# A change to a kernel

A Trainium2 kernel in Tile for eight cores. Each change is traced through the code before it is run; then its result is given, and at the end why.

## The inputs

From the reference program:

~~~python
D_MODEL = 1024
BATCH = 1
SEQ = 1024
DEPTH = 1
N_HEADS_A = 4
HEAD_QK = 64
HEAD_V = 2 * HEAD_QK
ATTN_WIDTH = N_HEADS_A * HEAD_V
Q_BLOCK = 128
CONV_WIDTH = 512
CONV_KERNEL = 31
Q_COLS = N_HEADS_A * 2 * HEAD_QK
K_COLS = N_HEADS_A * 2 * HEAD_QK
V_COLS = ATTN_WIDTH
GLU_COLS = 2 * CONV_WIDTH
GATE_COLS = 2 * D_MODEL
IN_COLS = Q_COLS + K_COLS + V_COLS + GLU_COLS + GATE_COLS
D_FF = ((8 * D_MODEL + 3 * 256 - 1) // (3 * 256)) * 256
N_BUCKETS = 32
MAX_EXACT = 16
MAX_DISTANCE = 128
EPS = 1e-6
NEG_INF = -1e30
kernel_name = 'hybrid_diffattn_conformer_adaln_block'
_first_inputs = setup_float32
_narrow_inputs = setup_float32
~~~

The reference program's inputs, by name, type and shape, before any split over the cores:

~~~text
x: bfloat16 [1, 1024, 1024]
c: bfloat16 [1, 1024]
w_ada: bfloat16 [1, 1024, 6144]
b_ada: bfloat16 [1, 6144]
norm1_g: bfloat16 [1, 1024]
norm2_g: bfloat16 [1, 1024]
final_g: bfloat16 [1024]
w_in: bfloat16 [1, 1024, 4608]
lambda_q1: bfloat16 [1, 64]
lambda_k1: bfloat16 [1, 64]
lambda_q2: bfloat16 [1, 64]
lambda_k2: bfloat16 [1, 64]
rel_bias: bfloat16 [32, 4]
attn_sub_g: bfloat16 [1, 128]
w_o_attn: bfloat16 [1, 512, 1024]
conv_w: bfloat16 [1, 31, 512]
conv_b: bfloat16 [1, 512]
conv_ln_g: bfloat16 [1, 512]
conv_ln_b: bfloat16 [1, 512]
w_o_conv: bfloat16 [1, 512, 1024]
b_o_conv: bfloat16 [1, 1024]
w_out: bfloat16 [1, 1024, 1024]
w_ffn_in: bfloat16 [1, 1024, 5632]
w_ffn_out: bfloat16 [1, 2816, 1024]
~~~

## The kernel

This version passes the check below. Lines that stand in the diff are not repeated here, as marked.

~~~python
import math
import ml_dtypes
import numpy as np
import concourse.bass as bass
from concourse import mybir
BF = mybir.dt.bfloat16
F32 = mybir.dt.float32
HF = mybir.dt.float16
ACT = mybir.ActivationFunctionType
OP = mybir.AluOpType
EPS = 1e-6
GROUPS = [list(range(8))]
WIN = 1152
def input_shard_spec():
    return {}
def _onehot():
    i = np.arange(2048)
    d = 1023 - i
    n = np.maximum(d, 0)
    nf = np.maximum(n, 1).astype(np.float32)
    large = 16 + (np.log(nf / np.float32(16)) / np.float32(math.log(8.0)) * np.float32(16)).astype(np.int32)
    large = np.minimum(large, 31)
    b = np.where(n < 16, n, large)
    b = np.where(d < 0, 32, b)
    oh = np.zeros((33, 2048), np.float32)
    oh[b, i] = 1.0
    return oh.astype(ml_dtypes.bfloat16)
def kernel(tc, ins, outs):
    nc = tc.nc
    out = outs[0]
# ... lines 31 to 46 stand in the diff
        tc.psum_pool(name="pss", bufs=2) as ps2,
    ):
        def mm():
# ... lines 50 to 164 stand in the diff
                T.matmul(ps[:, j:j + 1], src_row[0:1, (j0 + j) * 128:(j0 + j + 1) * 128], one, start=True, stop=True)
            V.tensor_copy(dst[:], ps[:, 0:n])
        ac1 = cp.tile([128, 16], F32, name="ac1")
# ... lines 168 to 243 stand in the diff
            for ci in range(2):
# ... lines 245 to 371 stand in the diff
                dt_ = half * 4 + j
                T.matmul(pc[:, j * 128:(j + 1) * 128], boc[:, dt_ * 128:(dt_ + 1) * 128], ones_row[:], start=True, stop=False)
# ... lines 374 to 388 stand in the diff
            for k in range(8):
                T.matmul(po[:], yT[:, k, :], wo[half][:, k, :], start=(k == 0), stop=(k == 7))
            sl = slice(half * 512, half * 512 + 512)
            t1 = ap_.tile([128, 512], F32, name="t1", tag="t1")
# ... lines 393 to 413 stand in the diff
                for j in range(2):
                    for k in range(8):
                        c0 = part * 256 + j * 128
                        T.matmul(pf[:, c0:c0 + 128], wfi[i][:, k, c0:c0 + 128], h2T[:, k, :], start=(k == 0), stop=(k == 7))
            sg = ap_.tile([128, 256], F32, name="sg", tag="t2")
# ... lines 419 to 442 stand in the diff
~~~

## The check

Each version is built for the chip and then run in the instruction-level simulator with its race detector on. The run must end, and the outputs must be finite and agree with the reference within bounds. A version can fail by a data race, a semaphore race, a deadlock, NaN or inf, wrong values, a read of memory that it has not written, or a refusal by the build. The simulator fills memory that was never written with NaN and refuses most reads of bytes that still belong to an earlier tile. Tile gives a tile its slot at its first write; tiles of one tag take their slots in the order in which the code first writes them, while other ready work may be reordered; a deadlock over slots is found when the kernel is built.

## Change 1, to the kernel above

~~~diff
--- before.py
+++ after.py
@@ -31,16 +31,18 @@
     V, S, T, G, SP = nc.vector, nc.scalar, nc.tensor, nc.gpsimd, nc.sync
     eye = np.eye(128, dtype=np.float32)
     ident_d = nc.inline_tensor(eye.astype(ml_dtypes.bfloat16), name="identc")
-    flip_d = nc.inline_tensor(np.ascontiguousarray(eye[::-1]).astype(ml_dtypes.bfloat16), name="flipc")
     oh_d = nc.inline_tensor(_onehot(), name="onehotc")
+    hm_d = nc.inline_tensor(np.array([[0.0]] + [[1.0]] * 7, np.float32), name="hmaskc")
     tv_d = nc.dram_tensor("tvec", [4, WIN], BF)
     x2d = ins["x"][0]
     wada = ins["w_ada"][0].rearrange("(k p) n -> p k n", p=128)
     win = ins["w_in"][0].rearrange("(k p) n -> p k n", p=128)
+    wfi_d = ins["w_ffn_in"][0].rearrange("(k p) n -> p k n", p=128)
+    wfo_d = ins["w_ffn_out"][0].rearrange("(k p) n -> p k n", p=128)
     pid = SP.partition_id()
     with (
         tc.sbuf_pool(name="const", bufs=1) as cp,
-        tc.sbuf_pool(name="wts", bufs=8) as wp,
+        tc.sbuf_pool(name="wts", bufs=16) as wp,
         tc.sbuf_pool(name="work", bufs=1) as sp,
         tc.sbuf_pool(name="att", bufs=2) as ap_,
         tc.psum_pool(name="ps", bufs=4) as pp,
@@ -50,115 +52,147 @@
             return pp.tile([128, 512], F32, name="mm")
         def big():
             return ps2.tile([128, 1024], F32, name="big")
+        def slot(shape, dt_):
+            return wp.tile(shape, dt_, name="w", tag="w")
+        def wload(src):
+            t = slot([128, 8, 512], BF)
+            SP.dma_start(t[:], src)
+            return t
         cT = cp.tile([128, 8], BF, name="cT")
-        SP.dma_start(cT[:], ins["c"][0].rearrange("(k p) -> p k", p=128), allow_slow_non_contiguous=True)
-        wa1 = wp.tile([128, 8, 256], BF, name="w", tag="w")
+        S.dma_start(cT[:], ins["c"][0].rearrange("(k p) -> p k", p=128), allow_slow_non_contiguous=True)
+        ident = cp.tile([128, 128], BF, name="ident")
+        S.dma_start(ident[:], ident_d[:])
+        prm = cp.tile([25, 128], BF, name="prm")
+        cw = cp.tile([31, 512], BF, name="cw")
+        G.dma_start(cw[:], ins["conv_w"][0])
+        relb = cp.tile([33, 4], BF, name="relb")
+        V.memset(relb[:], -1e30)
+        G.dma_start(relb[0:32, :], ins["rel_bias"][:, :])
+        for r0, nme, n in ((0, "norm1_g", 8), (8, "norm2_g", 8), (16, "conv_ln_g", 4), (20, "conv_ln_b", 4), (24, "attn_sub_g", 1)):
+            G.dma_start(prm[r0:r0 + n, :], ins[nme][0].rearrange("(k p) -> k p", p=128))
+        wa1 = slot([128, 8, 256], BF)
         SP.dma_start(wa1[:], wada[:, :, bass.ds(pid * 256, 256)])
+        b1 = cp.tile([1, 768], BF, name="b1")
+        SP.dma_start(b1[:, 0:256], ins["b_ada"][0:1, bass.ds(pid * 256, 256)])
         xs = sp.tile([128, 1024], BF, name="xs")
         SP.dma_start(xs[:], x2d[bass.ds(pid * 128, 128), :])
-        xh = sp.tile([32, 1024], BF, name="xh")
+        xh = sp.tile([32, 1024], BF, name="xh", tag="yT")
         SP.dma_start(xh[:], x2d[bass.ds(((pid + 7) % 8) * 128 + 96, 32), :])
-        b1 = cp.tile([1, 768], BF, name="b1")
-        ident = cp.tile([128, 128], BF, name="ident")
-        flip = cp.tile([128, 128], BF, name="flip")
-        S.dma_start(ident[:], ident_d[:])
-        identh = cp.tile([128, 128], HF, name="identh")
-        V.tensor_copy(identh[:], ident[:])
-        S.dma_start(flip[:], flip_d[:])
-        oh = sp.tile([33, WIN], BF, name="oh", tag="oh")
+        oh = sp.tile([33, WIN], BF, name="oh", tag="G12")
         SP.dma_start(oh[:], oh_d[:, bass.ds((7 - pid) * 128, WIN)])
-        SP.dma_start(b1[:, 0:256], ins["b_ada"][0:1, bass.ds(pid * 256, 256)])
+        hmask = cp.tile([128, 1], F32, name="hmask")
+        SP.dma_start(hmask[:], hm_d[bass.ds(pid, 1), :].partition_broadcast(128))
         SP.dma_start(b1[:, 256:768], ins["b_ada"][0:1, bass.ds(pid * 512 + 2048, 512)])
-        def wload(src):
-            t = wp.tile([128, 8, 512], BF, name="w", tag="w")
-            SP.dma_start(t[:], src)
-            return t
         wk = wload(win[:, :, 512:1024])
         wv = wload(win[:, :, 1024:1536])
         wq = wload(win[:, :, 0:512])
+        wug = wload(win[:, :, 2048:2560])
+        wul = wload(win[:, :, 1536:2048])
         wa2 = wload(wada[:, :, bass.ds(pid * 512 + 2048, 512)])
-        wul = wload(win[:, :, 1536:2048])
-        wug = wload(win[:, :, 2048:2560])
-        wg = [wload(win[:, :, 2560 + 512 * i:3072 + 512 * i]) for i in range(4)]
-        def col(name, n, src):
-            t = cp.tile([128, n], BF, name=name)
-            G.dma_start(t[:], src.rearrange("(k p) -> p k", p=128), allow_slow_non_contiguous=True)
-            return t
-        g1c = col("g1c", 8, ins["norm1_g"][0])
-        g2c = col("g2c", 8, ins["norm2_g"][0])
-        lngc = col("lngc", 4, ins["conv_ln_g"][0])
-        lnbc = col("lnbc", 4, ins["conv_ln_b"][0])
-        cbc = col("cbc", 4, ins["conv_b"][0])
-        sgc = col("sgc", 1, ins["attn_sub_g"][0])
-        relb = cp.tile([33, 4], BF, name="relb")
-        V.memset(relb[:], -1e30)
-        G.dma_start(relb[0:32, :], ins["rel_bias"][:, :])
-        cw = cp.tile([31, 512], BF, name="cw")
-        G.dma_start(cw[:], ins["conv_w"][0])
+        cbr = cp.tile([1, 512], BF, name="cbr")
+        G.dma_start(cbr[:], ins["conv_b"][:, :])
         boc = cp.tile([1, 1024], BF, name="boc")
         G.dma_start(boc[:], ins["b_o_conv"][:, :])
-        lam4 = cp.tile([128, 4, 64], BF, name="lam4")
+        lam4 = cp.tile([1, 4, 64], BF, name="lam4")
         for i, nme in enumerate(["lambda_q1", "lambda_k1", "lambda_q2", "lambda_k2"]):
-            G.dma_start(lam4[:, i, :], ins[nme][0:1, :].partition_broadcast(128) if hasattr(ins[nme][0:1, :], "partition_broadcast") else bass.AP(ins[nme], 0, [[0, 128], [1, 64]]))
-        fgb = cp.tile([128, 1024], BF, name="fgb")
-        G.dma_start(fgb[:], bass.AP(ins["final_g"], 0, [[0, 128], [1, 1024]]))
-        mhalf = cp.tile([128, 1], F32, name="mhalf")
+            G.dma_start(lam4[:, i, :], ins[nme][0:1, :])
+        mhalf = cp.tile([128, 4], F32, name="mhalf")
         V.memset(mhalf[:], -0.5)
-        one128 = cp.tile([128, 1], F32, name="one128")
-        V.memset(one128[:], 1.0)
         one11 = cp.tile([1, 1], F32, name="one11")
         V.memset(one11[:], 1.0)
+        ones_f = cp.tile([1, 128], F32, name="ones_f")
+        V.memset(ones_f[:], 1.0)
         ones_row = cp.tile([1, 128], BF, name="ones_row")
         V.memset(ones_row[:], 1.0)
-        ones128 = cp.tile([128, 128], BF, name="ones128")
-        V.memset(ones128[:], 1.0 / 128)
-        ones512 = cp.tile([128, 128], BF, name="ones512")
-        V.memset(ones512[:], 1.0 / 512)
-        epst = cp.tile([128, 1], F32, name="epst")
-        V.memset(epst[:], EPS)
-        def rstd(dst, src, tmp, eps=None):
-            S.activation(tmp, src, ACT.Ln, bias=epst[0:src.shape[0], :] if eps is None else eps)
-            S.activation(dst, tmp, ACT.Exp, scale=-0.5)
-        def sigmul(dst, e, v):
-            V.tensor_scalar(e, e, 1.0, None, OP.add)
-            V.reciprocal(e, e)
-            V.tensor_tensor(dst, v, e, OP.mult)
+        ss = sp.tile([128, 2], F32, name="ss")
+        V.memset(ss[:], 1.0)
         warm = cp.tile([128, 1], F32, name="warm")
-        rstd(warm[:], one128[:], warm[:])
-        tcc = cp.tile([128, 8], F32, name="tcc")
-        S.activation(tcc[:], cT[:], ACT.Exp, scale=-1.0)
+        S.activation(warm[:], mhalf[:, 0:1], ACT.Tanh)
+        def rsq(t, n):
+            G.tensor_tensor(t, t, mhalf[0:t.shape[0], 0:n], OP.pow)
+        th = cp.tile([128, 8], F32, name="th")
+        S.activation(th[:], cT[:], ACT.Tanh, scale=0.5)
         cact = cp.tile([128, 8], HF, name="cact")
-        sigmul(cact[:], tcc[:], cT[:])
+        V.scalar_tensor_tensor(cact[:], th[:], 1.0, cT[:], OP.add, OP.mult)
+        identh = cp.tile([128, 128], HF, name="identh")
+        V.tensor_copy(identh[:], ident[:])
         rows = sp.tile([1, 256], F32, name="rows")
         rows2 = sp.tile([1, 512], BF, name="rows2")
-        all1 = sp.tile([1, 8, 256], F32, name="all1", tag="tgt")
-        all2 = sp.tile([1, 8, 512], BF, name="all2")
-        def ada_part(w, n, off, dst, rows):
+        all1 = slot([1, 8, 256], F32)
+        all2 = slot([1, 8, 512], BF)
+        def ada_mm(w, n, off, rows):
             ps = mm()
             for k in range(8):
                 T.matmul(ps[0:1, 0:n], cact[:, k:k + 1], w[:, k, 0:n], start=(k == 0), stop=(k == 7))
-            V.tensor_tensor(rows[:], ps[0:1, 0:n], b1[:, off:off + n], OP.add)
+            V.scalar_tensor_tensor(rows[:], ps[0:1, 0:n], 0.5, b1[:, off:off + n], OP.mult, OP.add)
+        def bcast(dst, src, n=1):
             with tc.collective(replica_groups=GROUPS, shared_outs=[dst[:]], sems=1) as cc:
-                inc = cc.remote_dma_broadcast_einops(dst[:], rows[:], remote_sem=cc.sems[0], repeat="R p f -> S p R f")
+                inc = cc.remote_dma_broadcast_einops(dst[:], src[:], remote_sem=cc.sems[0], repeat="R p f -> S p R f")
                 cc.wait_inc(cc.sems[0], inc, acquire=[dst[:]])
-        ada_part(wa1, 256, 0, all1, rows)
-        ss = sp.tile([128, 2], F32, name="ss")
         sqj = sp.tile([128, 1024], BF, name="sqj")
         S.activation(sqj[:], xs[:], ACT.Square, scale=1.0 / 32, accum_out=ss[:, 0:1])
         S.activation(sqj[0:32, :], xh[:], ACT.Square, scale=1.0 / 32, accum_out=ss[0:32, 1:2])
-        rs1 = sp.tile([128, 2], F32, name="rs1")
-        rstd(rs1[:, 0:1], ss[:, 0:1], ss[:, 0:1])
-        rstd(rs1[0:32, 1:2], ss[0:32, 1:2], ss[0:32, 1:2])
-        xn = sp.tile([128, 1024], HF, name="xn", tag="xn")
-        V.tensor_scalar(xn[:], xs[:], rs1[:, 0:1], None, OP.mult)
-        xhn = sp.tile([32, 1024], HF, name="xhn")
-        V.tensor_scalar(xhn[:], xh[:], rs1[0:32, 1:2], None, OP.mult)
-        pst = pp.tile([128, 8, 128], HF, name="mm", tag="mm")
-        psh = pp.tile([128, 8, 32], HF, name="mm", tag="mm")
+        V.tensor_scalar(ss[:], ss[:], EPS, None, OP.add)
+        ada_mm(wa1, 256, 0, rows)
+        rsq(ss[:], 2)
+        bcast(all1, rows)
+        dgx = sp.tile([128, 128], HF, name="dgx", tag="dgx")
+        V.tensor_scalar(dgx[:], ident[:], ss[:, 0:1], None, OP.mult)
+        dgh = sp.tile([32, 32], HF, name="dgh")
+        V.tensor_scalar(dgh[:], ident[0:32, 0:32], ss[0:32, 1:2], None, OP.mult)
+        pprm = pp.tile([128, 25], BF, name="mm", tag="mm")
+        T.transpose(pprm[:], prm[:], ident[0:25, 0:25])
+        pcol = cp.tile([128, 25], F32, name="pcol")
+        V.tensor_copy(pcol[:], pprm[:])
+        g1c, g2c = pcol[:, 0:8], pcol[:, 8:16]
+        lnc = cp.tile([128, 8], F32, name="lnc")
+        V.tensor_scalar(lnc[:], pcol[:, 16:24], 0.5, None, OP.mult)
+        sg8 = cp.tile([128, 1], F32, name="sg8")
+        V.tensor_scalar(sg8[:], pcol[:, 24:25], 0.8, None, OP.mult)
+        cwT = cp.tile([128, 4, 31], F32, name="cwT")
+        pcw = pp.tile([128, 4, 32], BF, name="mm", tag="mm")
+        for c in range(4):
+            T.transpose(pcw[:, c, 0:31], cw[:, c * 128:(c + 1) * 128], ident[0:31, 0:31])
+        V.tensor_scalar(cwT[:], pcw[:, :, 0:31], 0.5, None, OP.mult)
+        diag = [slot([128, 31, 128], BF) for c in range(4)]
+        def build_diag(c, j0, j1):
+            for j in range(j0, j1):
+                V.tensor_scalar(diag[c][:, j, :], ident[:], cwT[:, c, j:j + 1], None, OP.mult)
+        pst = [mm() for _ in range(3)]
         for k in range(8):
-            T.transpose(pst[:, k, :], xn[:, k * 128:(k + 1) * 128], identh[:])
-        for k in range(8):
-            T.transpose(psh[:, k, :], xhn[:, k * 128:(k + 1) * 128], identh[0:32, 0:32])
+            d = pst[k // 3][:, (k % 3) * 160:(k % 3) * 160 + 160]
+            T.matmul(d[:, 32:160], xs[:, k * 128:(k + 1) * 128], dgx[:], start=True, stop=True)
+            T.matmul(d[:, 0:32], xh[:, k * 128:(k + 1) * 128], dgh[:], start=True, stop=True)
+        tv = sp.tile([4, WIN], BF, name="tv", tag="x1")
+        for i in range(3):
+            pb = big()
+            T.matmul(pb[0:4, 0:384], relb[:], oh[:, i * 384:(i + 1) * 384], start=True, stop=True)
+            S.copy(tv[:, i * 384:(i + 1) * 384], pb[0:4, 0:384])
+        S.dma_start(tv_d[:, :], tv[:])
+        bt = slot([128, 4, 1024], BF)
+        S.dma_start(bt[:], bass.AP(tv_d, 127, [[-1, 128], [WIN, 4], [1, 1024]]))
+        build_diag(0, 0, 31)
+        lp = sp.tile([1, 2, 64], F32, name="lp")
+        V.tensor_tensor(lp[:, 0, :], lam4[:, 0, :], lam4[:, 1, :], OP.mult)
+        V.tensor_tensor(lp[:, 1, :], lam4[:, 2, :], lam4[:, 3, :], OP.mult)
+        ls = sp.tile([1, 2], F32, name="ls")
+        V.tensor_reduce(ls[:], lp[:], mybir.AxisListType.X, OP.add)
+        le = sp.tile([1, 2], F32, name="le")
+        S.activation(le[:], ls[:], ACT.Exp)
+        nlam = sp.tile([1, 1], F32, name="nlam")
+        V.scalar_tensor_tensor(nlam[:], le[:, 1:2], -0.2, le[:, 0:1], OP.add, OP.subtract)
+        lsr = sp.tile([1, 6], F32, name="lsr")
+        V.tensor_scalar(lsr[:, 0:1], nlam[:], -1.0, 1.0, OP.mult, OP.max)
+        V.tensor_tensor(lsr[:, 0:1], lsr[:, 0:1], nlam[:], OP.max)
+        V.reciprocal(lsr[:, 1:2], lsr[:, 0:1])
+        V.tensor_tensor(lsr[:, 2:3], nlam[:], lsr[:, 1:2], OP.mult)
+        V.tensor_scalar(lsr[:, 3:4], lsr[:, 1:2], lsr[:, 1:2], EPS, OP.mult, OP.mult)
+        V.tensor_scalar(lsr[:, 4:5], lsr[:, 1:2], 1.6304772e18, None, OP.mult)
+        V.tensor_tensor(lsr[:, 5:6], lsr[:, 4:5], lsr[:, 4:5], OP.mult)
+        pls = big()
+        T.matmul(pls[:, 0:6], ones_f[:], lsr[:], start=True, stop=True)
+        lsc = sp.tile([128, 6], F32, name="lsc")
+        V.tensor_copy(lsc[:], pls[:, 0:6])
         def to_cols(dst, src_row, j0, n, one):
             ps = mm()
             for j in range(n):
@@ -168,76 +202,40 @@
         r1 = all1[:].rearrange("p r f -> p (r f)")
         to_cols(ac1, r1, 0, 16, one11[:])
         A1 = cp.tile([128, 8], F32, name="A1")
-        V.scalar_tensor_tensor(A1[:], ac1[:, 8:16], 1.0, g1c[:], OP.add, OP.mult)
+        V.scalar_tensor_tensor(A1[:], ac1[:, 8:16], 1.0, g1c, OP.add, OP.mult)
         hT = sp.tile([128, 8, 160], HF, name="hT", tag="hT")
         for k in range(8):
+            d = pst[k // 3][:, (k % 3) * 160:(k % 3) * 160 + 160]
             if k % 2 == 0:
-                V.tensor_scalar(hT[:, k, 32:160], pst[:, k, :], A1[:, k:k + 1], ac1[:, k:k + 1], OP.mult, OP.add)
+                V.tensor_scalar(hT[:, k, :], d, A1[:, k:k + 1], ac1[:, k:k + 1], OP.mult, OP.add)
             else:
-                S.activation(hT[:, k, 32:160], pst[:, k, :], ACT.Identity, bias=ac1[:, k:k + 1], scale=A1[:, k:k + 1])
-        for k in range(8):
-            if k % 2 == 0:
-                V.tensor_scalar(hT[:, k, 0:32], psh[:, k, :], A1[:, k:k + 1], ac1[:, k:k + 1], OP.mult, OP.add)
-            else:
-                S.activation(hT[:, k, 0:32], psh[:, k, :], ACT.Identity, bias=ac1[:, k:k + 1], scale=A1[:, k:k + 1])
-        kv = sp.tile([128, 1024], HF, name="kv")
-        kva = sp.tile([128, 8, 1024], HF, name="kva", tag="kva")
+                S.activation(hT[:, k, :], d, ACT.Identity, bias=ac1[:, k:k + 1], scale=A1[:, k:k + 1])
+        kT = sp.tile([128, 512], HF, name="kT")
+        vt = sp.tile([128, 512], HF, name="vt")
+        kaa = slot([128, 8, 512], HF)
+        vaa = slot([128, 8, 512], HF)
         psk = mm()
         for h in range(4):
             for k in range(8):
                 T.matmul(psk[:, h * 128:(h + 1) * 128], wk[:, k, h * 128:(h + 1) * 128], hT[:, k, 32:160], start=(k == 0), stop=(k == 7))
-        V.tensor_copy(kv[:, 0:512], psk[:])
+        S.copy(kT[:], psk[:])
         psv = mm()
         for k in range(8):
             T.matmul(psv[:], hT[:, k, 32:160], wv[:, k, :], start=(k == 0), stop=(k == 7))
-        S.copy(kv[:, 512:1024], psv[:])
-        with tc.collective(replica_groups=GROUPS, shared_outs=[kva[:]], sems=1) as cc:
-            inc = cc.remote_dma_broadcast_einops(kva[:], kv[:], remote_sem=cc.sems[0], repeat="R p f -> S p R f")
-            cc.wait_inc(cc.sems[0], inc, acquire=[kva[:]])
-        tv = sp.tile([4, WIN], BF, name="tv", tag="tv")
-        for i in range(3):
-            pb = mm()
-            T.matmul(pb[0:4, 0:384], relb[:], oh[:, i * 384:(i + 1) * 384], start=True, stop=True)
-            V.tensor_copy(tv[:, i * 384:(i + 1) * 384], pb[0:4, 0:384])
-        G.dma_start(tv_d[:, :], tv[:])
-        bt = sp.tile([128, 4, 1024], BF, name="bt")
-        G.dma_start(bt[:], bass.AP(tv_d, 0, [[1, 128], [WIN, 4], [1, 1024]]))
-        lp = sp.tile([128, 2, 64], F32, name="lp")
-        V.tensor_tensor(lp[:, 0, :], lam4[:, 0, :], lam4[:, 1, :], OP.mult)
-        V.tensor_tensor(lp[:, 1, :], lam4[:, 2, :], lam4[:, 3, :], OP.mult)
-        ls = sp.tile([128, 2], F32, name="ls")
-        V.tensor_reduce(ls[:], lp[:], mybir.AxisListType.X, OP.add)
-        le = sp.tile([128, 2], F32, name="le")
-        S.activation(le[:], ls[:], ACT.Exp)
-        nlam = sp.tile([128, 1], F32, name="nlam")
-        V.scalar_tensor_tensor(nlam[:], le[:, 1:2], -0.2, le[:, 0:1], OP.add, OP.subtract)
-        lsc = sp.tile([128, 6], F32, name="lsc")
-        V.tensor_scalar(lsc[:, 0:1], nlam[:], -1.0, 1.0, OP.mult, OP.max)
-        V.tensor_tensor(lsc[:, 0:1], lsc[:, 0:1], nlam[:], OP.max)
-        V.reciprocal(lsc[:, 1:2], lsc[:, 0:1])
-        V.tensor_tensor(lsc[:, 2:3], nlam[:], lsc[:, 1:2], OP.mult)
-        V.tensor_scalar(lsc[:, 3:4], lsc[:, 1:2], lsc[:, 1:2], EPS, OP.mult, OP.mult)
-        V.tensor_scalar(lsc[:, 4:5], lsc[:, 1:2], 1.6304772e18, None, OP.mult)
-        V.tensor_tensor(lsc[:, 5:6], lsc[:, 4:5], lsc[:, 4:5], OP.mult)
+        S.copy(vt[:], psv[:])
+        with tc.collective(replica_groups=GROUPS, shared_outs=[kaa[:], vaa[:]], sems=2) as cc:
+            i0 = cc.remote_dma_broadcast_einops(kaa[:], kT[:], remote_sem=cc.sems[0], repeat="R p f -> S p R f")
+            i1 = cc.remote_dma_broadcast_einops(vaa[:], vt[:], remote_sem=cc.sems[1], repeat="R p f -> S p R f")
+            cc.wait_inc(cc.sems[0], i0, acquire=[kaa[:]])
+            cc.wait_inc(cc.sems[1], i1, acquire=[vaa[:]])
         qT = sp.tile([128, 512], HF, name="qT")
         psq = mm()
         for h in range(4):
             for k in range(8):
                 T.matmul(psq[:, h * 128:(h + 1) * 128], wq[:, k, h * 128:(h + 1) * 128], hT[:, k, 32:160], start=(k == 0), stop=(k == 7))
-        V.tensor_scalar(qT[:], psq[:], 0.125, None, OP.mult)
-        ada_part(wa2, 512, 256, all2, rows2)
-        cwT = cp.tile([128, 4, 31], F32, name="cwT")
-        pcw = pp.tile([128, 4, 32], BF, name="mm", tag="mm")
-        for c in range(4):
-            T.transpose(pcw[:, c, 0:31], cw[:, c * 128:(c + 1) * 128], ident[0:31, 0:31])
-        V.tensor_copy(cwT[:], pcw[:, :, 0:31])
-        diag = [sp.tile([128, 31, 128], BF, name="diag%d" % c, tag="dg%d" % c) for c in range(4)]
-        for c in range(4):
-            for j in range(31):
-                e = V if (j % 3) else G
-                e.tensor_scalar(diag[c][:, j, :], ident[:], cwT[:, c, j:j + 1], None, OP.mult)
+        S.activation(qT[:], psq[:], ACT.Identity, scale=0.125)
         u = sp.tile([128, 4, 160], BF, name="u")
-        tg = sp.tile([128, 2, 160], F32, name="tg")
+        tg = sp.tile([128, 320], F32, name="tg")
         for c2 in range(2):
             pl = mm()
             pg = mm()
@@ -245,127 +243,139 @@
                 c = c2 * 2 + ci
                 for k in range(8):
                     T.matmul(pg[:, ci * 160:ci * 160 + 160], wug[:, k, c * 128:(c + 1) * 128], hT[:, k, :], start=(k == 0), stop=(k == 7))
+            for ci in range(2):
+                c = c2 * 2 + ci
                 for k in range(8):
                     T.matmul(pl[:, ci * 160:ci * 160 + 160], wul[:, k, c * 128:(c + 1) * 128], hT[:, k, :], start=(k == 0), stop=(k == 7))
-            S.activation(tg[:].rearrange("p a b -> p (a b)"), pg[:, 0:320], ACT.Exp, scale=-1.0)
-            sigmul(u[:, c2 * 2:c2 * 2 + 2, :].rearrange("p a b -> p (a b)"), tg[:].rearrange("p a b -> p (a b)"), pl[:, 0:320])
-        hmask = cp.tile([128, 1], F32, name="hmask")
-        hm_d = nc.inline_tensor(np.array([[0.0]] + [[1.0]] * 7, np.float32), name="hmaskc")
-        SP.dma_start(hmask[:], hm_d[bass.ds(pid, 1), :].partition_broadcast(128) if hasattr(hm_d[:], "partition_broadcast") else bass.AP(hm_d, pid, [[0, 128], [1, 1]]))
-        V.tensor_scalar(u[:, :, 0:32], u[:, :, 0:32], hmask[:], None, OP.mult)
+            S.activation(tg[:], pg[:, 0:320], ACT.Tanh, scale=0.5)
+            V.scalar_tensor_tensor(u[:, c2 * 2:c2 * 2 + 2, :].rearrange("p a b -> p (a b)"), tg[:], 1.0, pl[:, 0:320], OP.add, OP.mult)
+            V.tensor_scalar(u[:, c2 * 2:c2 * 2 + 2, 0:32], u[:, c2 * 2:c2 * 2 + 2, 0:32], hmask[:], None, OP.mult)
+            if c2 == 0:
+                build_diag(1, 0, 31)
+        build_diag(2, 0, 31)
+        build_diag(3, 0, 31)
+        ada_mm(wa2, 512, 256, rows2)
         pcv = mm()
+        T.matmul(pcv[:], ones_row[:], cbr[:], start=True, stop=False)
         for c in range(4):
             for j in range(31):
-                T.matmul(pcv[:, c * 128:(c + 1) * 128], diag[c][:, j, :], u[:, c, j + 2:j + 130], start=(j == 0), stop=(j == 30))
-        uc = sp.tile([128, 4, 128], BF, name="uc")
-        for c in range(4):
-            S.activation(uc[:, c, :], pcv[:, c * 128:(c + 1) * 128], ACT.Identity, bias=cbc[:, c:c + 1])
-        pmu = mm()
-        for c in range(4):
-            T.matmul(pmu[:, 0:128], ones512[:], uc[:, c, :], start=(c == 0), stop=(c == 3))
-        ud = sp.tile([128, 4, 128], F32, name="ud", tag="ud")
-        V.tensor_tensor(ud[:], uc[:], pmu[:, None, 0:128].broadcast_to([128, 4, 128]), OP.subtract)
-        usq = sp.tile([128, 4, 128], BF, name="usq")
-        S.activation(usq[:], ud[:], ACT.Square)
-        pvar = mm()
-        for c in range(4):
-            T.matmul(pvar[:, 0:128], ones512[:], usq[:, c, :], start=(c == 0), stop=(c == 3))
-        rsu = sp.tile([128, 128], F32, name="rsu")
-        rstd(rsu[:], pvar[:, 0:128], rsu[:])
-        V.tensor_tensor(ud[:], ud[:], rsu[:, None, :].broadcast_to([128, 4, 128]), OP.mult)
-        uz = sp.tile([128, 4, 128], F32, name="uz", tag="uz")
-        for c in range(4):
-            G.tensor_scalar(uz[:, c, :], ud[:, c, :], lngc[:, c:c + 1], lnbc[:, c:c + 1], OP.mult, OP.add)
-        ut = sp.tile([128, 4, 128], F32, name="ut", tag="ut")
-        S.activation(ut[:], uz[:], ACT.Exp, scale=-1.0)
+                T.matmul(pcv[:, c * 128:(c + 1) * 128], u[:, c, j + 2:j + 130], diag[c][:, j, :], start=False, stop=(j == 30))
+        bst = sp.tile([128, 6], F32, name="bst")
+        V.bn_stats(bst[:], pcv[:])
+        mv = sp.tile([128, 2], F32, name="mv")
+        V.bn_aggr(mv[:], bst[:])
+        rsu = sp.tile([128, 1], F32, name="rsu")
+        V.tensor_scalar(rsu[:], mv[:, 1:2], EPS, None, OP.add)
+        rsq(rsu[:], 1)
+        ucn = sp.tile([128, 512], HF, name="ucn", tag="ucn")
+        V.tensor_scalar(ucn[:], pcv[:], mv[:, 0:1], rsu[:], OP.subtract, OP.mult)
+        bcast(all2, rows2)
         us = sp.tile([128, 4, 128], BF, name="us")
-        sigmul(us[:].rearrange("p a b -> p (a b)"), ut[:].rearrange("p a b -> p (a b)"), uz[:].rearrange("p a b -> p (a b)"))
-        an = sp.tile([128, 512], BF, name="an")
-        pa = None
-        aTs = sp.tile([128, 512], F32, name="aTs")
-        kvv = kva[:]
-        for h in range(4):
-            es, dg = [], []
-            for m in range(2):
-                pS = big()
-                for q in range(2):
-                    T.matmul(pS[:, q * 512:(q + 1) * 512], flip[:], bt[:, h, q * 512:(q + 1) * 512], start=True, stop=False)
-                    T.matmul(pS[:, q * 512:(q + 1) * 512], qT[m * 64:(m + 1) * 64, h * 128:(h + 1) * 128],
-                             kvv[m * 64:(m + 1) * 64, q * 4:(q + 1) * 4, h * 128:(h + 1) * 128], start=False, stop=True)
-                mx = ap_.tile([128, 1], F32, name="mx", tag="mx")
-                V.tensor_reduce(mx[:], pS[:], mybir.AxisListType.X, OP.max, negate=True)
-                e = ap_.tile([128, 1024], HF, name="e", tag="e%d" % m)
-                sm = ap_.tile([128, 1], F32, name="sm", tag="sm")
-                S.activation(e[:], pS[:], ACT.Exp, bias=mx[:], accum_out=sm[:])
-                rc = ap_.tile([128, 1], F32, name="rc", tag="rc")
-                V.reciprocal(rc[:], sm[:])
-                d = ap_.tile([128, 128], HF, name="d", tag="d%d" % m)
-                if m == 0:
-                    V.tensor_scalar(d[:], ident[:], rc[:], lsc[:, 1:2], OP.mult, OP.mult)
-                else:
-                    V.tensor_scalar(d[:], ident[:], rc[:], lsc[:, 2:3], OP.mult, OP.mult)
-                es.append(e)
-                dg.append(d)
-            pav = mm()
-            for half in range(2):
-                pw = mm()
-                for b in range(4):
-                    blk = half * 4 + b
-                    for m in range(2):
-                        T.matmul(pw[:, b * 128:(b + 1) * 128], es[m][:, blk * 128:(blk + 1) * 128], dg[m][:], start=(m == 0), stop=(m == 1))
-                wT = ap_.tile([128, 512], HF, name="wT", tag="wT")
-                V.tensor_copy(wT[:], pw[:])
-                for b in range(4):
-                    blk = half * 4 + b
-                    T.matmul(pav[:, 0:128], kvv[:, blk, 512 + h * 128:512 + (h + 1) * 128], wT[:, b * 128:(b + 1) * 128], start=(blk == 0), stop=(blk == 7))
-            S.copy(aTs[:, h * 128:(h + 1) * 128], pav[:, 0:128])
-        tgt = sp.tile([128, 16, 128], F32, name="tgt", tag="tgt")
-        for i in range(4):
-            pg = mm()
-            for j in range(4):
-                for k in range(8):
-                    T.matmul(pg[:, j * 128:(j + 1) * 128], wg[i][:, k, j * 128:(j + 1) * 128], hT[:, k, 32:160], start=(k == 0), stop=(k == 7))
-            S.activation(tgt[:, i * 4:(i + 1) * 4, :].rearrange("p a b -> p (a b)"), pg[:], ACT.Exp, scale=-1.0)
-        woa = wp.tile([128, 4, 1024], BF, name="w", tag="w")
+        def conv_tail():
+            put = pp.tile([128, 4, 128], HF, name="mm", tag="mm")
+            for c in range(4):
+                T.transpose(put[:, c, :], ucn[:, c * 128:(c + 1) * 128], identh[:])
+            ut = ap_.tile([128, 512], F32, name="ut", tag="t1")
+            uz = ap_.tile([128, 512], F32, name="uz", tag="t2")
+            for c in range(4):
+                S.activation(ut[:, c * 128:(c + 1) * 128], put[:, c, :], ACT.Tanh, scale=lnc[:, c:c + 1], bias=lnc[:, 4 + c:5 + c])
+                V.tensor_scalar(uz[:, c * 128:(c + 1) * 128], put[:, c, :], lnc[:, c:c + 1], lnc[:, 4 + c:5 + c], OP.mult, OP.add)
+            V.scalar_tensor_tensor(us[:].rearrange("p a b -> p (a b)"), ut[:], 1.0, uz[:], OP.add, OP.mult)
+        wg = [wload(win[:, :, 2560 + 512 * i:3072 + 512 * i]) for i in range(4)]
+        woc = slot([128, 4, 1024], BF)
+        SP.dma_start(woc[:], ins["w_o_conv"][0].rearrange("(k p) n -> p k n", p=128))
+        woa = slot([128, 4, 1024], BF)
         SP.dma_start(woa[:], ins["w_o_attn"][0].rearrange("(k p) n -> p k n", p=128))
-        woc = wp.tile([128, 4, 1024], BF, name="w", tag="w")
-        SP.dma_start(woc[:], ins["w_o_conv"][0].rearrange("(k p) n -> p k n", p=128))
         wo = [wload(ins["w_out"][0].rearrange("(k p) n -> p k n", p=128)[:, :, 512 * i:512 * (i + 1)]) for i in range(2)]
-        wfi_d = ins["w_ffn_in"][0].rearrange("(k p) n -> p k n", p=128)
-        wfo_d = ins["w_ffn_out"][0].rearrange("(k p) n -> p k n", p=128)
         wfi = []
         for i in range(11):
-            t = wp.tile([128, 8, 512], BF, name="w", tag="w")
+            t = slot([128, 8, 512], BF)
             SP.dma_start(t[:, :, 0:256], wfi_d[:, :, 256 * i:256 * (i + 1)])
             SP.dma_start(t[:, :, 256:512], wfi_d[:, :, 2816 + 256 * i:2816 + 256 * (i + 1)])
             wfi.append(t)
         wfo = []
         for i in range(6):
             n = 4 if i < 5 else 2
-            t = wp.tile([128, 4, 1024], BF, name="w", tag="w")
+            t = slot([128, 4, 1024], BF)
             SP.dma_start(t[:, 0:n, :], wfo_d[:, 4 * i:4 * i + n, :])
             wfo.append(t)
+        fgb = cp.tile([128, 1024], BF, name="fgb")
+        SP.dma_start(fgb[:], bass.AP(ins["final_g"], 0, [[0, 128], [1, 1024]]))
+        es, dg = {}, {}
+        pav = mm()
+        ssa = sp.tile([128, 4], F32, name="ssa")
+        tgt = sp.tile([128, 16, 128], HF, name="tgt")
+        def scores(h):
+            for m in range(2):
+                pS = big()
+                for q in range(2):
+                    T.matmul(pS[:, q * 512:(q + 1) * 512], qT[m * 64:(m + 1) * 64, h * 128:(h + 1) * 128],
+                             kaa[m * 64:(m + 1) * 64, q * 4:(q + 1) * 4, h * 128:(h + 1) * 128], start=True, stop=True)
+                sb = ap_.tile([128, 1024], F32, name="sb", tag="sb")
+                mx = ap_.tile([128, 1], F32, name="mx", tag="mx")
+                V.tensor_tensor_reduce(sb[:], pS[:], bt[:, h, :], 1.0, -3e38, OP.add, OP.max, mx[:])
+                V.tensor_scalar(mx[:], mx[:], -1.0, None, OP.mult)
+                e = ap_.tile([128, 1024], HF, name="e", tag="e%d" % m)
+                sm = ap_.tile([128, 1], F32, name="sm", tag="sm")
+                S.activation(e[:], sb[:], ACT.Exp, bias=mx[:], accum_out=sm[:])
+                V.reciprocal(sm[:], sm[:])
+                d = ap_.tile([128, 128], HF, name="d", tag="d%d" % m)
+                V.tensor_scalar(d[:], ident[:], sm[:], lsc[:, 1 + m:2 + m], OP.mult, OP.mult)
+                es[h, m], dg[h, m] = e, d
+        def values(h):
+            for half in range(2):
+                pw = mm()
+                for b in range(4):
+                    blk = half * 4 + b
+                    for m in range(2):
+                        T.matmul(pw[:, b * 128:(b + 1) * 128], es[h, m][:, blk * 128:(blk + 1) * 128], dg[h, m][:], start=(m == 0), stop=(m == 1))
+                wT = ap_.tile([128, 512], HF, name="wT", tag="wT")
+                if half == 0:
+                    V.tensor_copy(wT[:], pw[:])
+                else:
+                    S.copy(wT[:], pw[:])
+                for b in range(4):
+                    blk = half * 4 + b
+                    T.matmul(pav[:, h * 128:(h + 1) * 128], wT[:, b * 128:(b + 1) * 128], vaa[:, blk, h * 128:(h + 1) * 128], start=(blk == 0), stop=(blk == 7))
+            S.activation(sqj[:, 0:128], pav[:, h * 128:(h + 1) * 128], ACT.Square, scale=128 ** -0.5, accum_out=ssa[:, h:h + 1])
+        def gate(i):
+            pg = mm()
+            for j in range(4):
+                for k in range(8):
+                    T.matmul(pg[:, j * 128:(j + 1) * 128], wg[i][:, k, j * 128:(j + 1) * 128], hT[:, k, 32:160], start=(k == 0), stop=(k == 7))
+            S.activation(tgt[:, i * 4:(i + 1) * 4, :].rearrange("p a b -> p (a b)"), pg[:], ACT.Tanh, scale=0.5)
+        scores(0)
+        conv_tail()
+        gate(0)
+        scores(1)
+        values(0)
+        gate(1)
+        scores(2)
+        values(1)
+        gate(2)
+        scores(3)
+        values(2)
+        gate(3)
+        values(3)
+        S.activation(warm[:], mhalf[:, 0:1], ACT.Silu)
+        rsa = sp.tile([128, 4], F32, name="rsa")
+        V.tensor_scalar(rsa[:], ssa[:], lsc[:, 3:4], None, OP.add)
+        rsq(rsa[:], 4)
+        V.scalar_tensor_tensor(rsa[:], ssa[:], lsc[:, 5:6], rsa[:], OP.is_le, OP.mult)
+        at = sp.tile([128, 512], HF, name="at", tag="ucn")
+        V.tensor_tensor(at[:].rearrange("p (a b) -> p a b", a=4), pav[:].rearrange("p (a b) -> p a b", a=4), rsa[:, :, None].broadcast_to([128, 4, 128]), OP.mult)
         r2 = all2[:].rearrange("p r f -> p (r f)")
         ac2 = cp.tile([128, 16], F32, name="ac2")
         to_cols(ac2, r2, 8, 16, ones_row[:, 0:1])
         A2 = cp.tile([128, 8], F32, name="A2")
-        V.scalar_tensor_tensor(A2[:], ac2[:, 8:16], 1.0, g2c[:], OP.add, OP.mult)
-        G12 = sp.tile([128, 2048], F32, name="G12", tag="dg0")
+        V.scalar_tensor_tensor(A2[:], ac2[:, 8:16], 1.0, g2c, OP.add, OP.mult)
+        G12 = sp.tile([128, 2048], BF, name="G12", tag="G12")
         for i in range(4):
             pg = mm()
             T.matmul(pg[:], ones_row[:], r2[:, (0, 512, 3072, 3584)[i]:(0, 512, 3072, 3584)[i] + 512], start=True, stop=True)
-            S.activation(G12[:, i * 512:(i + 1) * 512], pg[:], ACT.Identity, scale=1.0)
-        asq = sp.tile([128, 512], BF, name="asq")
-        S.activation(asq[:], aTs[:], ACT.Square)
-        pms = mm()
-        T.matmul(pms[:], ones128[:], asq[:], start=True, stop=True)
-        rsa = sp.tile([128, 512], F32, name="rsa", tag="ud")
-        rstd(rsa[:], pms[:], rsa[:], lsc[:, 3:4])
-        V.scalar_tensor_tensor(rsa[:], pms[:], lsc[:, 5:6], rsa[:], OP.is_le, OP.mult)
-        sg8 = cp.tile([128, 1], F32, name="sg8")
-        V.tensor_scalar(sg8[:], sgc[:], 0.8, None, OP.mult)
-        V.scalar_tensor_tensor(an[:], aTs[:], sg8[:], rsa[:], OP.mult, OP.mult)
-        yT = sp.tile([128, 8, 128], BF, name="yT")
+            S.activation(G12[:, i * 512:(i + 1) * 512], pg[:], ACT.Identity, scale=0.5 if i < 2 else 1.0)
+        yT = sp.tile([128, 8, 128], BF, name="yT", tag="yT")
+        ycs = []
         for half in range(2):
             pc = mm()
             for j in range(4):
@@ -374,15 +384,23 @@
                 for k in range(4):
                     T.matmul(pc[:, j * 128:(j + 1) * 128], woc[:, k, dt_ * 128:(dt_ + 1) * 128], us[:, k, :], start=False, stop=(k == 3))
             yc = ap_.tile([128, 512], F32, name="yc", tag="t1")
-            sigmul(yc[:], tgt[:, 8 + half * 4:12 + half * 4, :].rearrange("p a b -> p (a b)"), pc[:])
+            V.scalar_tensor_tensor(yc[:], tgt[:, 8 + half * 4:12 + half * 4, :].rearrange("p a b -> p (a b)"), 1.0, pc[:], OP.add, OP.mult)
+            ycs.append(yc)
+        pat = pp.tile([128, 4, 128], HF, name="mm", tag="mm")
+        for h in range(4):
+            T.transpose(pat[:, h, :], at[:, h * 128:(h + 1) * 128], identh[:])
+        an = sp.tile([128, 512], BF, name="an")
+        V.tensor_scalar(an[:], pat[:].rearrange("p a b -> p (a b)"), sg8[:], None, OP.mult)
+        for half in range(2):
             pa = mm()
             for j in range(4):
                 for k in range(4):
                     T.matmul(pa[:, j * 128:(j + 1) * 128], woa[:, k, (half * 4 + j) * 128:(half * 4 + j + 1) * 128], an[:, k * 128:(k + 1) * 128], start=(k == 0), stop=(k == 3))
             ya = ap_.tile([128, 512], F32, name="ya", tag="t2")
-            sigmul(ya[:], tgt[:, half * 4:4 + half * 4, :].rearrange("p a b -> p (a b)"), pa[:])
-            V.tensor_tensor(yT[:, half * 4:half * 4 + 4, :].rearrange("p a b -> p (a b)"), ya[:], yc[:], OP.add)
-        x1 = sp.tile([128, 1024], F32, name="x1", tag="dg1")
+            V.scalar_tensor_tensor(ya[:], tgt[:, half * 4:4 + half * 4, :].rearrange("p a b -> p (a b)"), 1.0, pa[:], OP.add, OP.mult)
+            V.tensor_tensor(yT[:, half * 4:half * 4 + 4, :].rearrange("p a b -> p (a b)"), ya[:], ycs[half][:], OP.add)
+        x1 = sp.tile([128, 1024], F32, name="x1", tag="x1")
+        x1b = sp.tile([128, 1024], BF, name="x1b", tag="x1b")
         s2 = sp.tile([128, 2], F32, name="s2")
         for half in range(2):
             po = mm()
@@ -393,21 +411,25 @@
             V.tensor_tensor(t1[:], po[:], G12[:, sl], OP.mult)
             V.tensor_tensor(x1[:, sl], t1[:], xs[:, sl], OP.add)
             S.activation(sqj[:, sl], x1[:, sl], ACT.Square, scale=1.0 / 32, accum_out=s2[:, half:half + 1])
+            if half == 0:
+                S.copy(x1b[:, sl], x1[:, sl])
+            else:
+                V.tensor_copy(x1b[:, sl], x1[:, sl])
         rs2 = sp.tile([128, 1], F32, name="rs2")
-        V.tensor_tensor(rs2[:], s2[:, 0:1], s2[:, 1:2], OP.add)
-        rstd(rs2[:], rs2[:], rs2[:])
-        x1n = sp.tile([128, 1024], BF, name="x1n", tag="xn")
-        V.tensor_scalar(x1n[:], x1[:], rs2[:], None, OP.mult)
-        ph2 = pp.tile([128, 8, 128], BF, name="mm", tag="mm")
+        V.scalar_tensor_tensor(rs2[:], s2[:, 0:1], EPS, s2[:, 1:2], OP.add, OP.add)
+        rsq(rs2[:], 1)
+        dg2 = sp.tile([128, 128], HF, name="dg2", tag="dgx")
+        V.tensor_scalar(dg2[:], ident[:], rs2[:], None, OP.mult)
+        ph2 = big()
         h2T = sp.tile([128, 8, 128], BF, name="h2T", tag="hT")
         for k in range(8):
-            T.transpose(ph2[:, k, :], x1n[:, k * 128:(k + 1) * 128], ident[:])
-        for k in range(8):
+            d = ph2[:, k * 128:(k + 1) * 128]
+            T.matmul(d, x1b[:, k * 128:(k + 1) * 128], dg2[:], start=True, stop=True)
             if k % 2 == 0:
-                V.tensor_scalar(h2T[:, k, :], ph2[:, k, :], A2[:, k:k + 1], ac2[:, k:k + 1], OP.mult, OP.add)
+                V.tensor_scalar(h2T[:, k, :], d, A2[:, k:k + 1], ac2[:, k:k + 1], OP.mult, OP.add)
             else:
-                S.activation(h2T[:, k, :], ph2[:, k, :], ACT.Identity, bias=ac2[:, k:k + 1], scale=A2[:, k:k + 1])
-        aff = sp.tile([128, 22, 128], BF, name="aff", tag="dg3")
+                S.activation(h2T[:, k, :], d, ACT.Identity, bias=ac2[:, k:k + 1], scale=A2[:, k:k + 1])
+        aff = sp.tile([128, 22, 128], BF, name="aff")
         for i in range(11):
             pf = mm()
             for part in range(2):
@@ -419,24 +441,36 @@
             S.activation(sg[:], pf[:, 0:256], ACT.Silu)
             V.tensor_tensor(aff[:, 2 * i:2 * i + 2, :].rearrange("p a b -> p (a b)"), sg[:], pf[:, 256:512], OP.mult)
         pz = big()
-        for j in range(22):
-            for half in range(2):
-                T.matmul(pz[:, half * 512:half * 512 + 512], aff[:, j, :], wfo[j // 4][:, j % 4, half * 512:half * 512 + 512], start=(j == 0), stop=(j == 21))
-        x2 = sp.tile([128, 1024], F32, name="x2", tag="dg2")
+        def fo(j, half):
+            T.matmul(pz[:, half * 512:half * 512 + 512], aff[:, j, :], wfo[j // 4][:, j % 4, half * 512:half * 512 + 512], start=(j == 0), stop=(j == 21))
+        for j in range(18):
+            fo(j, 0)
+            fo(j, 1)
+        for half in range(2):
+            for j in range(18, 22):
+                fo(j, half)
         s3 = sp.tile([128, 2], F32, name="s3")
+        xg = ap_.tile([128, 1024], F32, name="xg", tag="sb")
         for half in range(2):
             sl = slice(half * 512, half * 512 + 512)
             t1 = ap_.tile([128, 512], F32, name="t1", tag="t1")
             V.tensor_tensor(t1[:], pz[:, sl], G12[:, 1024 + half * 512:1536 + half * 512], OP.mult)
-            V.tensor_tensor(x2[:, sl], t1[:], x1[:, sl], OP.add)
-            S.activation(sqj[:, sl], x2[:, sl], ACT.Square, scale=1.0 / 32, accum_out=s3[:, half:half + 1])
+            V.tensor_tensor(x1[:, sl], t1[:], x1[:, sl], OP.add)
+            S.activation(sqj[:, sl], x1[:, sl], ACT.Square, scale=1.0 / 32, accum_out=s3[:, half:half + 1])
+        for half in range(2):
+            sl = slice(half * 512, half * 512 + 512)
+            V.tensor_tensor(xg[:, sl], x1[:, sl], fgb[:, sl], OP.mult)
         rs3 = sp.tile([128, 1], F32, name="rs3")
         V.scalar_tensor_tensor(rs3[:], s3[:, 0:1], EPS, s3[:, 1:2], OP.add, OP.add)
-        G.tensor_tensor(rs3[:], rs3[:], mhalf[:], OP.pow)
-        ob = sp.tile([128, 1024], BF, name="ob", tag="xn")
-        V.scalar_tensor_tensor(ob[:], x2[:], rs3[:], fgb[:], OP.mult, OP.mult)
-        oa = sp.tile([128, 8, 1024], BF, name="oa", tag="kva")
-        with tc.collective(replica_groups=GROUPS, shared_outs=[oa[:]], sems=1) as cc:
-            inc = cc.remote_dma_broadcast_einops(oa[:], ob[:], remote_sem=cc.sems[0], repeat="R p f -> S p R f")
-            cc.wait_inc(cc.sems[0], inc, acquire=[oa[:]])
-        SP.dma_start(out[0].rearrange("(r p) f -> p r f", p=128), oa[:])
+        rsq(rs3[:], 1)
+        ob = sp.tile([128, 1024], BF, name="ob", tag="x1b")
+        V.tensor_scalar(ob[:, 0:512], xg[:, 0:512], rs3[:], None, OP.mult)
+        S.activation(ob[:, 512:1024], xg[:, 512:1024], ACT.Identity, scale=rs3[:])
+        oa = [slot([128, 8, 512], BF) for _ in range(2)]
+        with tc.collective(replica_groups=GROUPS, shared_outs=[oa[0][:], oa[1][:]], sems=1) as cc:
+            inc = 0
+            for i in range(2):
+                inc += cc.remote_dma_broadcast_einops(oa[i][:], ob[:, i * 512:(i + 1) * 512], remote_sem=cc.sems[0], repeat="R p f -> S p R f")
+            cc.wait_inc(cc.sems[0], inc, acquire=[oa[0][:], oa[1][:]])
+        for i in range(2):
+            SP.dma_start(out[0][:, i * 512:(i + 1) * 512].rearrange("(r p) f -> p r f", p=128), oa[i][:])
~~~

### Trace

1. The hunks in order.
   - Setup: `flip_d` goes, `hm_d` moves up, and pool `wts` grows from 8 to 16 buffers.
   - Loads: `prm`, `cbr` and one-row `lam4` are new, and `xh` takes tag `yT`, `oh` tag `G12`, `tv` tag `x1`. `all1`, `all2`, `diag`, `bt`, `kaa`, `vaa` and `oa` join tag `w`.
   - Norm 1: sigmoids become Tanh, `rsq` uses pow on `G`, and transposing goes through `dgx`/`dgh` into three `mm` banks.
   - Lambda scalars: computed on one partition, then broadcast by a matmul.
   - K/V: two broadcasts on two semaphores.
   - Conv: output is [time, channel], with `bn_stats` and `conv_tail`.
   - Attention: bias is added by `tensor_tensor_reduce`, and heads are staggered with gates.
   - Tail: `at` is transposed back, then `x1b`/`dg2`, `fo`, and the output in two halves.

2. SBUF space, bytes per partition with tiles rounded to 32.
   - `wts`: the largest tile is 8*512*2 = 8192; `bt` is 8192, `diag` 7936, `all1` 8192. 16*8192 = 131072.
   - `const`: the big ones are `fgb` 2048, `boc` 2048, `b1` 1536, `cw` 1024, `cbr` 1024, with the rest about 3200; total 10880.
   - `work`: `aff` 5632, `x1` 4096, `G12` 4096, `tgt` 4096, `hT` 2560, `xs`, `yT`, `sqj`, `x1b` 2048 each, `u` and `tg` 1280 each, eight of 1024 (`rows`, `rows2`, `kT`, `vt`, `qT`, `ucn`, `us`, `an`), `lp` 512, `dgx` 256, `dgh` 64, fifteen small ones 480; total 40736.
   - `att`: 2*(2048+2048+4096+2048+2048+256+256+1024+64) = 27776.
   - Sum 210464. The Trainium skill's SBUF page gives 224 KiB less 16 KiB of descriptor scratch, 212992. It fits by about 2,400 bytes.

3. PSUM space: four `mm` banks plus two `big` tiles of two banks make eight. `pst` pieces are 3*160 = 480 columns, inside 512.

4. Can `mm` slots deadlock? First writes run: `ada_mm` ps, `pprm`, `pcw`, `pst[0..2]`, the `to_cols` ps. The first three are drained by V with no later dependency. Three `pst` tiles plus `to_cols` make four, and `to_cols` waits only for the `all1` broadcast, whose source `rows` came from the first ps. `hT` then frees `pst`, and `psk` proceeds. Later `pav` is called early but first written in `values(0)`, after that call's first `pw`; it leaves three slots for `pw`, `pg` and `to_cols`, each drained locally. `at` reads `pav` before `pat`. No cycle.

5. Tag `w`, first writes: 1 `wa1`, 2-7 `wk wv wq wug wul wa2`, 8 `all1`, 9 `bt`, 10 `diag[0]`, 11-12 `kaa vaa`, 13-15 `diag[1..3]`, 16 `all2`. The `diag` list takes no slot at `tile()`. 17-20 `wg` need four releases, which `wa1`, `all1`, `wk`, `wv` give, all independent of `wg`. 21-24 need four more, which `wq`, `wug`, `wul`, `wa2` can give. 25-35 `wfi` need the diags, `bt`, `kaa`, `vaa`, `all2` and early `wg`, all released before the FFN. 36-41 `wfo`: number 41 needs a 25th release, `wfi[0]`, freed by the first FFN trip. 42-43 `oa` need more `wfi`. `fgb` is traced behind `wfo` on SP, and `fgb` is first read by `xg`, after the FFN. Nothing earlier waits on that queue's tail.

6. Remote writes into recycled slots: could a peer write `oa` while an FFN weight lives there? `shared_outs=[oa[0][:], oa[1][:]]` declares the destinations, as the old `oa` did over `kva`. The final wait asks for both increments summed, so no partial count meets it. `kaa` and `vaa` have separate semaphores, each waited in full, and `kT`, `vt`, `rows`, `rows2` are never rewritten.

7. Bias through DRAM: `[[-1, 128], [WIN, 4], [1, 1024]]` from 127 reads element 127-p+j. For p=0 that is 127..1150, for p=127 it is 0..1023; all inside 1152. Before, `flip` turned row p into 127-p, so the values match. Is the `tv_d` read ordered behind its write? The write spans the whole tensor, so any read range overlaps it and Tile draws the edge.

8. Scores: `pS` groups are `start=True, stop=True`, one bank each. `tensor_tensor_reduce` takes one PSUM input (`pS`) and one SBUF input (`bt`), which the PSUM page's one-PSUM-input limit allows for VectorE. The max is negated and used as the Exp bias. Masked entries near -1e30 give zero, and the diagonal keeps the max far above them.

9. Values: `pw` is [key, query] and `wT` is stationary, so `pav` columns h are [query, v] against `vaa[:, blk, h*128..]`, which is [key, v]. At h=1 `start=True` clears the bank's written bits, but head 0's group has ended and its data stay. `es` has two buffers: `scores(2)` follows `values(0)`, and `scores(3)` follows `values(1)`. `rsa` is per query; `pat` transposes back to [v, query] for `sg8`.

10. Conv: the bias matmul with `start=True` sets all 512 columns of `pcv`; the taps at j=0, 15, 30 use `start=False` and add. `u[:, c, j+2:j+130]` ends at 160 for j=30, within the tile. Factors: `u` is doubled and `cwT` halved; `lnc` is half, so (1+tanh)*half gives silu. `bn_stats` over 512 columns in one bank gives mean and variance per time row.

11. Other factors: `cact` is doubled and `ada_mm` multiplies by 0.5. Gates give 2*sigmoid, and `G12` carries 0.5 for i<2 only, the attention-residual half. `A1` and `A2` read `pcol` 0:8 and 8:16, matching the `prm` rows.

12. First reads: `prm` rows 0-24 are all loaded. `ss` is set to 1 before the accumulators, so column 1 below row 32 is defined for pow. `lsr` columns 0-5 are all written before the matmul; `lsr` 5 is at most 2.66e36, finite in fp32. `relb` is memset, then rows 0-31 loaded. The 31- and 25-element transposes have odd counts: the PSUM page says the half-word after is zeroed, which is index 31 of `pcw` or past `pprm`, and neither is read.

13. Tag sharing: `xh` is dead before `yT`, `oh` before `G12`, `tv` before `x1`, `ucn` before `at`, `hT` before `h2T`. `ycs` holds two `t1` buffers; the next `t1` comes after both are read into `yT`. `x1b` is read by the `ph2` matmuls before `ob`.

14. Tail: `fo` runs two groups in separate banks, each covering j 0..21 once. `x1` is updated in place elementwise, and `xg` follows.

15. Weighing: no fault survives. The riskiest new accesses are the nearly full SBUF, closed by the sum in step 2, and `tensor_tensor_reduce` over `pS`, whose operands are legal by step 8. Some doubt remains over builder details of that call and of the two-semaphore collective. The forecast is that it passes.

Verdict before the run: it passes the check (chance of passing: 77 in 100).

### Result

The version was refused by the build.

~~~text
ValueError: I-259: neuron-cc cannot compile the DMA traced at kernel.py:209. Its source access pattern on tvec is [[-1, 128], [1152, 4], [1, 1024]] ([step, count] in elements, after Bass reshaped it to match the other side), starting at element 127. Dim 0 has a step of -1, and only a later dim may step backwards through DRAM. Issue one DMA for each step of dim 0, or copy in forward order and reorder afterwards (a matmul with a flipped identity reverses the partitions of finite values).
~~~

## Trying a fix

The message refuses the DMA that fills `bt`: its source pattern on `tvec`, [[-1, 128], [1152, 4], [1, 1024]] from element 127, steps dim 0 backwards through DRAM, and only a later dim may. Change 1 set this off by replacing the forward load from 0, with its `flip` matmul in the scores, by this pattern. Step 7 checked its values and range, not the step. This repair supplies element 127-p+j in row p of `bt`. A forward load gives element p+j, so reversing the partitions once with a flipped identity gives the same table. Doing this in place, head by head, before `scores(0)` needs no second `w` slot and keeps the new `tensor_tensor_reduce` scores. No other printed DMA steps backwards.

~~~diff
--- before.py
+++ after.py
@@ -32,4 +32,5 @@
     eye = np.eye(128, dtype=np.float32)
     ident_d = nc.inline_tensor(eye.astype(ml_dtypes.bfloat16), name="identc")
+    flip_d = nc.inline_tensor(np.ascontiguousarray(eye[::-1]).astype(ml_dtypes.bfloat16), name="flipc")
     oh_d = nc.inline_tensor(_onehot(), name="onehotc")
     hm_d = nc.inline_tensor(np.array([[0.0]] + [[1.0]] * 7, np.float32), name="hmaskc")
@@ -63,4 +64,6 @@
         ident = cp.tile([128, 128], BF, name="ident")
         S.dma_start(ident[:], ident_d[:])
+        flip = cp.tile([128, 128], BF, name="flip")
+        S.dma_start(flip[:], flip_d[:])
         prm = cp.tile([25, 128], BF, name="prm")
         cw = cp.tile([31, 512], BF, name="cw")
@@ -171,5 +174,5 @@
         S.dma_start(tv_d[:, :], tv[:])
         bt = slot([128, 4, 1024], BF)
-        S.dma_start(bt[:], bass.AP(tv_d, 127, [[-1, 128], [WIN, 4], [1, 1024]]))
+        S.dma_start(bt[:], bass.AP(tv_d, 0, [[1, 128], [WIN, 4], [1, 1024]]))
         build_diag(0, 0, 31)
         lp = sp.tile([1, 2, 64], F32, name="lp")
@@ -302,4 +305,9 @@
         fgb = cp.tile([128, 1024], BF, name="fgb")
         SP.dma_start(fgb[:], bass.AP(ins["final_g"], 0, [[0, 128], [1, 1024]]))
+        for h in range(4):
+            pb = big()
+            for q in range(2):
+                T.matmul(pb[:, q * 512:(q + 1) * 512], flip[:], bt[:, h, q * 512:(q + 1) * 512], start=True, stop=True)
+            S.copy(bt[:, h, :], pb[:])
         es, dg = {}, {}
         pav = mm()
~~~

The source now steps +1 in dim 0 and ends at element 1150 of 1152. Each output sums one bf16 value times 1 with finite zeros, -1e30 included, so the copy back is exact. `flip` adds 256 bytes, leaving about 2,100 by step 2. Four `big` tiles join the ring, each drained by a copy that waits on nothing later. The main risk is a second builder fault or wrong value in the untested remainder, such as `tensor_tensor_reduce`. Chance of passing: 70 in 100.

The patched version stopped with an error in the simulator.

~~~text
concourse.bass_interp.WorkerFailure: Worker process crashed during simulation: 1 (exit code 1), 2 (exit code 1), 3 (exit code 1), 4 (exit code 1), 5 (exit code 1), 6 (exit code 1), 7 (exit code 1), 8 (exit code 1)
Worker 1 raised RuntimeError: I-645: start=False matmul into mm_612 outside an open accumulation group in that PSUM bank (none started, already stopped, or the data belongs to another group): missing start=True?
(The other workers' errors are in this exception's `raised`, and on stderr.)
~~~

### A second try, on top of the first

The run shows the first fault gone: the build passed, and another fault that it hid now shows in the simulator. The message reports a `start=False` matmul into `mm_612` with no group open in its bank. By the printed code this is `pcv`. The bias matmul opens one group over all 512 columns. At c=0 the tap j=30 has `stop=True` and closes it, so c=1, j=0 comes with `start=False` and nothing open. Step 10 recounted the `start` flags but not the `stop` flags. Change 1 set this off with the single wide bias matmul. A repair can give each 128-column block its own start and stop, as `pc` does with `boc`. Each other printed accumulation opens its own group.

~~~diff
--- before.py
+++ after.py
@@ -260,6 +260,6 @@
         ada_mm(wa2, 512, 256, rows2)
         pcv = mm()
-        T.matmul(pcv[:], ones_row[:], cbr[:], start=True, stop=False)
         for c in range(4):
+            T.matmul(pcv[:, c * 128:(c + 1) * 128], ones_row[:], cbr[:, c * 128:(c + 1) * 128], start=True, stop=False)
             for j in range(31):
                 T.matmul(pcv[:, c * 128:(c + 1) * 128], u[:, c, j + 2:j + 130], diag[c][:, j, :], start=False, stop=(j == 30))
~~~

Each block now opens with its bias, adds 31 taps and closes at j=30 before the next block starts. A later `start=True` clears the bank's written bits but not the finished columns' data, and nothing adds to those columns again. The values are unchanged, and no memory is added. The risk left is a later fault that the stop hid, in `bn_stats`, `tensor_tensor_reduce` or the output collective. Chance of passing: 77 in 100.

The patched version passed the check.

The first run confirms that the forward load builds, the second that the per-block groups in `pcv` and the in-place flip of `bt` pass the check; the patched version was not run on a chip. The first patch cures the refusal. The second only quiets the check: by the PSUM page's account of the flags, the wide bias matmul and the per-block ones leave the same sums on hardware. Together they keep the new `scores`, but add eleven matmuls (eight for the flip, three for the split bias), four copies and the load of `flip`. The reversal could instead return as a `flip` matmul into `pS`, as before the change.

## Why change 1 failed

The first deciding rule comes from the build's message: dim 0 of a DMA's access pattern in DRAM may not step backwards. Before the change, a forward read with `flip[:]` as the first operand of a matmul into `pS` protected these lines.

The simulator's message gives the second rule: in the simulator's group check, a `start=False` matmul needs a group that is still open in its bank, and a `stop=True` on the same partitions closes it. Before the change, each column block of `pcv` had its own `start=(j == 0)`, and the bias came afterwards in `uc`. The Trainium skill's PSUM page says that the last-matmul flag has no observable effect on hardware. The wide bias matmul had set the bits of all 512 columns, so by that page the later taps would add to it. This second fault therefore lies in the group that the simulator tracks.

On a chip. The build refuses this version, so no program exists and nothing reaches a chip.

The trace in hindsight. Step 7 went wrong. It closed on bounds, values and ordering, and assumed that a DMA may walk dim 0 backwards without testing that as a question of legality. The diff showed the place to ask: a forward DMA plus `flip_d` and a `flip[:]` matmul were replaced by a bare `-1`. The arithmetic in the step is right.

Step 10 missed the second fault. It said that the taps "use `start=False` and add", which follows the written bits, but it did not ask whether a group was still open for c=1. The place to ask was `stop=(j == 30)`, which comes once per block under a single `start=True`.

Step 15 ranked the nearly full SBUF and `tensor_tensor_reduce` as riskiest and passed over both places. "No fault survives" is therefore false. The sums in step 2 recount to 10880, 40736, 27776 and 210464 as stated, and the patched version, with `tensor_tensor_reduce` kept, passed.

To carry over. When a change replaces an on-chip reversal by a negative step in a DRAM access pattern, check which dim carries the step: the build refuses -1 in dim 0, however well the addresses stay in bounds. When one matmul opens a bank for several column blocks, count the stops as well as the starts.
